# A change to a kernel

A Trainium2 kernel in Tile. Each change is traced through the code before it is run; then its result is given, and at the end why.

## The inputs

From the reference program:

~~~python
D_MODEL = 1024
BATCH = 1
SEQ = 256
DEPTH = 2
RET_HEADS = 4
RET_HEAD_DIM = 64
RET_WIDTH = RET_HEADS * RET_HEAD_DIM
RET_CHUNK = 128
SSM_GROUP_CH = 16
SSM_GROUPS = 16
SSM_WIDTH = SSM_GROUPS * SSM_GROUP_CH
SSM_STATE = 64
MLA_HEADS = 4
MLA_NOPE = 128
MLA_ROPE = 64
MLA_V = 128
MLA_QK = MLA_NOPE + MLA_ROPE
MLA_WIDTH = MLA_HEADS * MLA_V
MLA_Q_RANK = 256
MLA_KV_RANK = 128
ATTN_BLOCK = 128
D_MIX = RET_WIDTH + SSM_WIDTH + MLA_WIDTH
ROPE_DIM = 64
ROPE_BASE = 10000.0
D_FF = 3584
N_EXPERTS = 8
TOP_K = 2
MOE_BLOCK = 128
N_DENSE = (DEPTH + 1) // 2
N_MOE = DEPTH // 2
EPS = 1e-6
NEG_INF = -1e30
IN_SPLITS = (RET_WIDTH, RET_WIDTH, RET_WIDTH, RET_WIDTH, SSM_WIDTH, MLA_Q_RANK, MLA_KV_RANK, MLA_ROPE)
IN_COLS = sum(IN_SPLITS)
kernel_name = 'hybrid_retnet_s5_mla_moe_block'
~~~

The reference program's inputs, by name, type and shape:

~~~text
x: float32 [1, 256, 1024]
c: float32 [1, 1024]
positions: int32 [1, 256]
ada_w: float32 [2, 1024, 6144]
ada_b: float32 [2, 6144]
norm_pre_mix: float32 [2, 1024]
norm_post_mix: float32 [2, 1024]
norm_pre_ffn: float32 [2, 1024]
norm_post_ffn: float32 [2, 1024]
w_in: float32 [2, 1024, 1728]
ret_norm: float32 [2, 256]
ssm_a_re: float32 [2, 16, 64]
ssm_a_im: float32 [2, 16, 64]
ssm_b_re: float32 [2, 16, 64, 16]
ssm_b_im: float32 [2, 16, 64, 16]
ssm_c_re: float32 [2, 16, 16, 64]
ssm_c_im: float32 [2, 16, 16, 64]
ssm_d: float32 [2, 16, 16]
ssm_log_dt: float32 [2, 16]
ssm_glu_w: float32 [2, 256, 256]
ssm_glu_b: float32 [2, 256]
ssm_norm: float32 [2, 256]
mla_q_norm: float32 [2, 256]
mla_w_uq: float32 [2, 256, 768]
mla_kv_norm: float32 [2, 128]
mla_w_ukv: float32 [2, 128, 1024]
mla_norm: float32 [2, 512]
w_out: float32 [2, 1024, 1024]
ffn_w_gate: float32 [1, 1024, 3584]
ffn_w_up: float32 [1, 1024, 3584]
ffn_w_down: float32 [1, 3584, 1024]
moe_router: float32 [1, 1024, 8]
moe_w_gate: float32 [1, 8, 1024, 3584]
moe_w_up: float32 [1, 8, 1024, 3584]
moe_w_down: float32 [1, 8, 3584, 1024]
~~~

## The kernel

This version passes the check below. Parts that the changes do not touch are left out, as marked.

~~~python
import math
from contextlib import ExitStack
import numpy as np
import concourse.bass as bass
import concourse.tile as tile
from concourse import mybir
import concourse._compat as _compat
def _quiet(msg, *args, **kwargs):
    pass
_compat.warn_once_per_call_stack = _quiet
_compat.log.warn_once_per_call_stack = _quiet
F32 = mybir.dt.float32
F32R = mybir.dt.float32r
I32 = mybir.dt.int32
U32 = mybir.dt.uint32
AF = mybir.ActivationFunctionType
OP = mybir.AluOpType
AX = mybir.AxisListType
L = 2
D = 1024
DFF = 3584
NE = 8
EPS = 1e-6
IN_COLS = 1728
TWO_PI = 2.0 * math.pi
MAGIC = 1.5 * 2.0 ** 23
E32 = float(np.float32(math.e))
E_REST = math.log(math.e / E32)
def _parts_of_two_pi():
    out, rest = [], TWO_PI
    for _ in range(3):
        e = math.floor(math.log2(rest))
        q = 2.0 ** (e - 8)
        c = math.floor(rest / q) * q
        out.append(c)
        rest -= c
    out.append(float(np.float32(rest)))
    return out
PI_PARTS = _parts_of_two_pi()
C_ID, C_ONE, C_I32, C_E4, C_INV, C_MID, C_LT, C_IOTA, C_E8, C_MIX, C_CAUS, C_DEC = (
    0, 128, 256, 288, 292, 324, 324, 452, 580, 588, 588, 716)
C_END = C_DEC + 4 * 256
def shape_constants():
# ... lines 44 to 47 left out
    k[:, C_I32:C_I32 + 32] = np.tile(np.eye(32), (4, 1))
# ... lines 49 to 61 left out
PC_PRE_MIX, PC_PRE_FFN, PC_RET, PC_SSM, PC_QN, PC_KVN, PC_MLN, PC_GLB, PC_SSD, PC_ARE, PC_AIM, PC_LDT, PC_C, PC_N = (
    0, 16, 32, 36, 40, 44, 46, 54, 58, 62, 78, 94, 110, 118)
WIN = (('u', 1024, 256, 0, 8), ('m0', 1280, 448, 0, 4), ('m1', 1280, 448, 4, 8), ('q0', 0, 512, 0, 4),
       ('q1', 0, 512, 4, 8), ('v0', 512, 512, 0, 4), ('v1', 512, 512, 4, 8))
def lay_out(i):
    o = {'positions': i['positions'], 'k_const': shape_constants()}
    cols = lambda v: v.reshape(-1, 128).T
    pc = np.zeros((128, PC_N), np.float32)
    for off, v in ((PC_PRE_MIX, i['norm_pre_mix']), (PC_PRE_FFN, i['norm_pre_ffn']), (PC_RET, i['ret_norm']),
                   (PC_SSM, i['ssm_norm']), (PC_QN, i['mla_q_norm']), (PC_KVN, i['mla_kv_norm']),
# ... lines 72 to 74 left out
        v = cols(v)
        pc[:, off:off + v.shape[1]] = v
    o['k_par'] = pc
    s5 = np.zeros((L, 2, 64, 4, 8, 2, 16), np.float32)
    for j, v in enumerate((i['ssm_b_re'], i['ssm_b_im'])):
# ... lines 80 to 103 left out
    return {n: np.ascontiguousarray(v) for n, v in o.items()}
ORDER0 = ('xxBZxRZBBxMOxxZxxxNxONPxxxSPZZZZZZxxxMZZxxxxZxZxxxxxBZBBBBxOSSBZBxZMPxPxPZZZxMZZZxZZPZxZBx'
          'xxNxxxxSxPRMxxPxxxxOBBxSxPZRZSZSxPPMxZBxxBSxRZxPxONSxxBxxPBxxMxMxxxBSSOPBZMxPSxBxBxSxZxxBM'
          'RxSxxPMxRMBSxxxxRxMxBxOZxMxxMxxxxZBMSxBxRBSSMBOMBMMBBMxxMMBPORxS')
ORDER1 = ('PRxPRRBBxBBPBPPxxxOxSxxxxPxxPPxSPSRxBxxSxxOBxxBxPBRMBxxSPxxBBxxxSxORRPxMxxBBxxSSMxSMSMMORP'
          'BxPMMMSMBMBRBSMOBMMBxxBBxxBxxMOMPPRBPOOSxxx')
CST_PAD, ADP_PAD = 104, 48
class Null:
    def __getattr__(self, name):
        return self
    def __call__(self, *args, **kwargs):
        return self
    def __getitem__(self, key):
        return self
    def __iter__(self):
        return iter(())
    def __enter__(self):
        return self
    def __exit__(self, *args):
        return False
class Stream:
    def __init__(self, K, order=None):
        self.K, self.order, self.dry = K, order or [], order is None
        self.next, self.tiles, self.used = 0, {}, [0, 0, 0, 0]
    def pump(self):
        K = self.K
        while self.next < len(self.order):
            key, src, shapes, phase = self.order[self.next]
            if callable(src):
                if not K.places:
                    return
                src = src(K.places)
            free = [n > u for n, u in zip((K.NS, K.NSY, K.NSX if phase == K.phase else 0), self.used)]
            if True in free:
                where = free.index(True)
                t = (K.stg, K.stgy, K.stgx)[where].tile([128, 2048], F32, name="st")
            elif K.once:
                where, t = 3, K.once.pop()
            else:
                return
            self.used[where] += 1
            w = sum(k * n for k, n in shapes)
            K.nc.sync.dma_start(t[:, :w], src)
            views, o = [], 0
            for k, n in shapes:
                views.append(t[:, o:o + k * n].rearrange("p (k n) -> p k n", n=n))
                o += k * n
            self.tiles[key] = (views, where)
            self.next += 1
    def get(self, key, src, *shapes):
        if self.dry:
            self.order.append((key, src, shapes, self.K.phase))
            return [self.K.null] * len(shapes)
        self.pump()
        return self.tiles[key][0]
    def loaded(self, key):
        self.pump()
        return key in self.tiles
    def done(self, key):
        if self.dry:
            return
        self.used[self.tiles.pop(key)[1]] -= 1
        self.pump()
class Halves:
    def __init__(self, halves):
        self.halves = halves
    def __getitem__(self, i):
        n = self.halves[0].shape[1]
        return self.halves[i[1] // n][(i[0], i[1] % n) + i[2:]]
class Kernel:
    NS = 5
    NSX = NSY = 0
    stgx = stgy = once = None
    NH = 5
    NC = DFF // 512
    KINDS = 'sbbbbsss'
    TURNS = (0, 1, 2, 5, 3, 6, 4, 7)
    places = None
    def __init__(self, tc, a, dbg=None, order=None):
        self.a, self.dbg = a, dbg or {}
        self.null = Null()
        self.tc = tc if order is not None else self.null
        nc = self.nc = self.tc.nc
        self.T, self.V, self.S, self.G = nc.tensor, nc.vector, nc.scalar, nc.gpsimd
# ... lines 188 to 190 left out
        self.porder, self.wanted = [], set()
        if order is not None:
            order, self.porder = order
        self.stream = Stream(self, order)
    def dump(self, name, ap):
        if name in self.dbg:
            self.nc.sync.dma_start(self.a['dbg_' + name], ap)
    def bank(self, tag):
        return self.psum.tile([128, 512], F32, name=tag, bufs={'a': 4, 'b': 3, 'd': 1}[tag])
    def bg(self, n=1):
        for _ in range(n):
            if self.queue:
                self.queue.pop(0)()
    def split_half(self, raw, j, E=None):
        _, k, n = raw.shape
        k //= 2
        hi, lo = (self.spl.tile([128, 1024], F32R, name=name)[:, :k * n].rearrange("p (k n) -> p k n", n=n)
                  for name in ("wh", "wl"))
        src = raw[:, j * k:(j + 1) * k]
        self.S.copy(hi, src)
        (E or self.V).tensor_sub(lo, src, hi.bitcast(F32))
        return hi, lo
    def ahead(self, n=1, E=None):
        if self.stream.dry:
            return
        while n and self.pnext < 2 * len(self.porder):
            if self.plive >= self.NH or not self.stream.loaded(self.porder[self.pnext // 2]):
                return
            self.emit_split(E)
            n -= 1
    def emit_split(self, E=None):
        i, j = divmod(self.pnext, 2)
        key = self.porder[i]
        self.parts.setdefault(key, []).append(self.split_half(self.stream.tiles[key][0][0], j, E))
        self.plive += 1
        self.pnext += 1
        if j:
            self.stream.done(key)
    def want(self, key, src, k, n):
        if self.stream.dry and key not in self.wanted:
            self.wanted.add(key)
            self.stream.get(key, src, (k, n))
            self.porder.append(key)
    def w_piece(self, key, src, k, n):
        if self.stream.dry:
            self.want(key, src, k, n)
            return self.null, self.null
        self.stream.pump()
        while len(self.parts.get(key, ())) < 2:
            self.emit_split()
        return tuple(Halves(v) for v in zip(*self.parts[key]))
    def w_done(self, key, ahead=9):
        if self.stream.dry:
            return
        self.plive -= len(self.parts.pop(key))
        if ahead:
            self.ahead(ahead)
    def w_half(self, key, ahead=9):
        if self.stream.dry:
            return
        self.parts[key].pop(0)
        self.plive -= 1
        if ahead:
            self.ahead(ahead)
    def rpow(self, out, src, scale, n):
        self.V.tensor_scalar(out, src, scale, EPS, op0=OP.mult, op1=OP.add)
        self.G.tensor_tensor(out, out, self.mhalf[:, :n], op=OP.pow)
    def rsq2(self, ss):
        self.V.scalar_tensor_tensor(ss[:, 0:1], ss[:, 0:1], EPS, ss[:, 1:2], op0=OP.add, op1=OP.add)
        self.G.tensor_tensor(ss[:, 0:1], ss[:, 0:1], self.mhalf[:, :1], op=OP.pow)
    def wkt(self, shape, name, dt=F32, bufs=None):
        b = 4
        for n in shape[1:]:
            b *= n
        if b > 8192:
            raise ValueError(name)
        for lim, tag in ((4096, "h8"), (2048, "f4"), (1024, "f2"), (512, "f1")):
            if b > lim:
                t = self.wk.tile([128, 2 * lim // 4], dt, name=name, tag=tag, bufs=self.SLOTS[tag])
                return self.shaped(t, shape)
        return self.wk.tile(shape, dt, name=name, bufs=bufs or 1)
    def shaped(self, t, shape):
        w = 1
        for n in shape[1:]:
            w *= n
        v = t[:shape[0], :w]
        if len(shape) == 3:
            v = v.rearrange("p (a b) -> p a b", a=shape[1])
        elif len(shape) == 4:
            v = v.rearrange("p (a b c) -> p a b c", a=shape[1], b=shape[2])
        elif len(shape) == 5:
            v = v.rearrange("p (a b c d) -> p a b c d", a=shape[1], b=shape[2], c=shape[3])
        return v
    def setup(self):
        nc, a, cst = self.nc, self.a, self.cst
        cst.tile([128, CST_PAD], F32, name="cpad")
        self.adp.tile([128, ADP_PAD], F32, name="apad")
        kc = self.kc = cst.tile([128, C_MIX], F32, name="kc")
        self.km = self.adp.tile([128, C_END - C_MIX], F32, name="km")
        pc = self.pc = cst.tile([128, PC_N], F32, name="pc")
        nc.sync.dma_start(pc, a['k_par'])
        nc.sync.dma_start(kc[:, :C_MID], a['k_const'][:, :C_MID])
        pos = self.pos = self.adp.tile([128, 2], I32, name="pos")
        nc.scalar.dma_start(pos, a['positions'].rearrange("o (t p) -> p (o t)", p=128))
        self.load_layer(0, nc.scalar)
        self.x = cst.tile([128, 2, D], F32, name="x")
        self.rs = [cst.tile([128, 2], F32, name=f"rs{t}") for t in range(2)]
        self.dg = [self.adp.tile([128, 128], F32, name=f"dg{t}") for t in range(2)]
        nc.scalar.dma_start(self.x, a['x'])
        self.router = self.adp.tile([128, 8, 8], F32, name="router")
        self.ident = kc[:, C_ID:C_ID + 128]
        self.ones = kc[:, C_ONE:C_ONE + 128]
        self.mhalf = cst.tile([128, 8], F32, name="mhalf")
        self.G.memset(self.mhalf, -0.5)
        self.ebase = cst.tile([128, 8], F32, name="ebase")
        self.G.memset(self.ebase, E32)
        cs = cst.tile([128, 8], F32, name="cs")
        self.S.activation(cs, pc[:, PC_C:PC_C + 8], AF.Silu)
        self.c32 = self.adp.tile([128, 8, 32], F32, name="c32")
        self.V.tensor_copy(self.c32, cs[:, :, None].to_broadcast([128, 8, 32]))
        self.ldt = pc[:, PC_LDT:PC_LDT + 16]
    def setup_late(self):
        nc, a = self.nc, self.a
        nc.scalar.dma_start(self.kc[:, C_MID:], a['k_const'][:, C_MID:C_MIX])
        nc.scalar.dma_start(self.km, a['k_const'][:, C_MIX:])
        nc.scalar.dma_start(self.router.rearrange("p k e -> p (k e)"), a['router'])
    def rope_tables(self):
        cst, kc, pos = self.cst, self.kc, self.pos
        posf = self.adp.tile([128, 2], F32, name="posf")
# ... lines 320 to 325 left out
        self.cos2 = self.adp.tile([128, 2, 2, 32], F32, name="cos2")
        self.sin2 = self.adp.tile([128, 2, 2, 32], F32, name="sin2")
# ... lines 328 to 333 left out
    def sincos(self, x, n, sn, cs):
        V = self.V
# ... lines 336 to 348 left out
    def pexp(self, out, x, tmp, n):
        self.G.tensor_tensor(out, self.ebase[:, :n], x, op=OP.pow)
        self.V.tensor_scalar(tmp, x, E_REST, 1.0, op0=OP.mult, op1=OP.add)
        self.V.tensor_mul(out, out, tmp)
    def load_layer(self, l, q):
        t = self.P[l] = self.s5p.tile([128, 4, 8, 32], F32, name="s5par")
        q.dma_start(t.rearrange("p a g h -> p (a g h)"), self.a['k_s5'][l])
    def load_bias(self, l, u):
        t = self.b4[l, u] = self.adp.tile([128, 512], F32, name="b4", bufs=2)
        self.nc.gpsimd.dma_start(t, self.a['ada_b'][l, u][:, None, :].to_broadcast([4, 32, 512]))
    def ada_steps(self, l, u):
        state = {}
        gs = slice(64 * (u - 1), 64 * u)
        def piece(k):
            def f():
                if k == 0:
                    state['p'] = self.bank("d")
                    if u == 0:
                        self.m4 = self.adp.tile([128, 512], F32, name="m4")
# ... lines 368 to 375 left out
                for g in range(4):
                    self.T.matmul(state['p'][32 * g:32 * g + 32, :], self.c32[:, k, :],
                                  st[:, 0, g * 512:(g + 1) * 512], start=(k == 0), stop=(k == 7),
                                  skip_group_check=True)
                self.stream.done(key)
            return f
        def total():
            r = state['r'] = self.b4.pop((l, u))
            self.V.tensor_add(r, state['p'], r)
            if u:
                self.V.tensor_mul(r[gs], r[gs], self.m4[gs])
        def fin():
# ... lines 388 to 393 left out
            def rowb(g0, name):
                t = (self.adp if name == 'Gm' else self.cst).tile([128, 1024], F32, name=name)
                d = self.dram.tile([2, 512], F32, name="rowd")
                self.nc.gpsimd.dma_start(d, r[32 * g0:32 * g0 + 64:32, :])
                self.nc.gpsimd.dma_start(t, d.rearrange("a (o n) -> o (a n)", o=1).to_broadcast([128, 1024]))
                return t
            def put(key, g0, gain):
                t = self.cst.tile([128, 8], F32, name=key, bufs=2)
                tv, src = t.rearrange("p (g i) -> p g i", g=2), pcs[:, g0:g0 + 2]
                if gain is None:
                    self.V.tensor_copy(tv, src)
                else:
                    gn = self.pc[:, gain + 8 * l:gain + 8 * l + 8].rearrange("p (g i) -> p g i", g=2)
                    self.V.scalar_tensor_tensor(tv, src, 1.0, gn, op0=OP.add, op1=OP.mult)
                self.mod[l, key] = t
            if u == 0:
                put('Bm', 0, None)
                put('Am', 2, PC_PRE_MIX)
            elif u == 1:
                self.mod[l, 'Gm'] = rowb(0, "Gm")
                put('Bf', 2, None)
            else:
                put('Af', 0, PC_PRE_FFN)
                self.mod[l, 'Gf'] = rowb(2, "Gf")
                if l == L - 1:
                    self.fold_router(l)
        return [piece(i) for i in range(8)] + [total, fin]
    def s5_prep(self, l, E, E2, E3):
        V, T, S, P = self.V, self.T, self.S, self.P[l]
        tl = lambda shape, name: self.s5p.tile(shape, F32, name=name)
        par = self.pc[:, PC_ARE:PC_ARE + 32].rearrange("p (c l g) -> p l c g", c=2, l=2)[:, l]
        n8 = lambda name, n=1: tl([128, n, 8], "s5" + name)
        bc = lambda v, n: v[:, None].to_broadcast([128, n] + list(v.shape[1:]))
        dt, pr, r, tmp = n8("dt"), n8("pr", 2), n8("r"), n8("tmp")
        self.pexp(dt[:, 0], self.ldt[:, 8 * l:8 * l + 8], tmp[:, 0], 8)
        V.tensor_mul(pr, par, dt.to_broadcast([128, 2, 8]))
        self.pexp(r[:, 0], pr[:, 0], tmp[:, 0], 8)
        yield
        Q = tl([128, 5, 3, 2, 8], "Q")
        LP = Q[:, :, 1:3, 0]
        V.memset(Q[:, 4], 0.0)
        V.memset(Q[:, 4, 1], 1.0)
        pw = lambda k: Q[:, 4 - k]
        self.sincos(pr[:, 1], 8, pw(1)[:, 2, 1], pw(1)[:, 1, 1])
        V.tensor_mul(pw(1)[:, 1:3, 0], pw(1)[:, 1:3, 1], r.to_broadcast([128, 2, 8]))
        V.tensor_scalar(pw(1)[:, 0], pw(1)[:, 2], -1.0, None, op0=OP.mult)
        def cmul(o, x, y, q):
            V.tensor_mul(q[0], bc(x[:, 1], 2), y[:, 1:3])
            V.tensor_mul(q[1], bc(x[:, 2], 2), y[:, 0:2])
            V.tensor_add(o[:, 1:3], q[0], q[1])
            V.tensor_scalar(o[:, 0], o[:, 2], -1.0, None, op0=OP.mult)
# ... lines 445 to 473 left out
        BB = tl([128, 2, 8, 128], "BB")
        sq4 = lambda: (tl([128, 4, 4, 32], "q1"), tl([128, 4, 4, 32], "q2"))
        for c in range(2):
            for g4 in range(2):
                gs = slice(4 * g4, 4 * g4 + 4)
                pre = self.s5p.tile([128, 4, 4, 32], F32, name="pre", tag="s5x")
# ... lines 480 to 490 left out
        CZ = tl([128, 2, 5, 8, 32], "CZ")
# ... lines 492 to 507 left out
        TT = tl([128, 2, 4, 32], "TT")
# ... lines 509 to 521 left out
        W = tl([128, 2, 8, 64], "W")
# ... lines 523 to 542 left out
        R4 = self.s5p.tile([128, 8, 64], F32, name="R4", tag="s5x")
# ... lines 544 to 546 left out
    def norm(self, t, diag=True):
        ss = self.rs[t]
        sq = [self.wkt([128, 512], "nsq") for _ in range(2)]
        for h in range(2):
            self.S.activation(sq[h], self.x[:, t, h * 512:(h + 1) * 512], AF.Square, scale=D ** -0.5,
                              accum_out=ss[:, h:h + 1])
        self.rsq2(ss)
        if diag:
            self.V.tensor_scalar(self.dg[t], self.ident, ss[:, 0:1], None, op0=OP.mult)
    def turn_x(self, t, k4):
        p = self.bank("a")
        for k in range(4):
            kk = 4 * k4 + k
            self.T.matmul(p[:, k * 128:(k + 1) * 128], self.x[:, t, kk * 128:(kk + 1) * 128], self.dg[t],
                          start=True, stop=True)
        return p
    def gain_x(self, p, k4, A, B):
        hf = self.wkt([128, 4, 128], "hf")
        for k in range(4):
            kk = 4 * k4 + k
            src, a, b = p[:, k * 128:(k + 1) * 128], A[:, kk:kk + 1], B[:, kk:kk + 1]
            if k4:
                self.V.tensor_scalar(hf[:, k], src, a, b, op0=OP.mult, op1=OP.add)
            else:
                self.S.activation(hf[:, k], src, AF.Identity, bias=b, scale=a)
        return hf
    def parts_of_h(self):
        return self.wkt([128, 8, 256], "hh", F32R), self.wkt([128, 8, 256], "hl", F32R)
    def turn_h(self, t, A, B):
        ps = [self.turn_x(t, k4) for k4 in range(2)]
        return [self.gain_x(ps[k4], k4, A, B) for k4 in range(2)]
    def split_h(self, t, hf, parts):
        hh, hl = parts
        ts = slice(t * 128, (t + 1) * 128)
        for k4 in range(2):
            ks = slice(4 * k4, 4 * k4 + 4)
            self.S.copy(hh[:, ks, ts], hf[k4])
            self.V.tensor_sub(hl[:, ks, ts], hf[k4], hh[:, ks, ts].bitcast(F32))
    def enter(self, parts, A, B):
        self.end_post()
        hf = self.turn_h(0, A, B)
        yield
        self.end_norm()
        self.split_h(0, hf, parts)
        yield
        self.split_h(1, self.turn_h(1, A, B), parts)
    def end_post(self):
        if self.tail:
            self.drain(self.post(1, *self.tail))
    def end_norm(self, diag=True):
        if self.tail:
            self.norm(1, diag)
        self.tail = None
    def mm3(self, out, xh, xl, wh, wl, start, stop):
        self.T.matmul(out, xh, wh, start=start, stop=False, skip_group_check=True)
        self.T.matmul(out, xh, wl, start=False, stop=False, skip_group_check=True)
        self.T.matmul(out, xl, wh, start=False, stop=stop, skip_group_check=True)
    def rope(self, out, src, t, nh, tmp):
        V = self.V
        c = self.cos2[:, t][:, None].to_broadcast([128, nh, 2, 32])
        s = self.sin2[:, t][:, None]
        V.tensor_mul(out, src, c)
        for h in range(2):
            V.tensor_mul(tmp[:, :, h], src[:, :, 1 - h], s[:, :, h].to_broadcast([128, nh, 32]))
        V.tensor_add(out, out, tmp)
    def post(self, t, ys, gate, room=None):
        V, S = self.V, self.S
        ss = self.wkt([128, 2], f"pss{t}")
        hs = [slice(h * 512, (h + 1) * 512) for h in range(2)]
        temp = lambda i, name, h: room[i][:, hs[h]] if room else self.wkt([128, 512], name)
        yg = []
        for h in range(2):
            S.activation(temp(0, "psq", h), ys[h], AF.Square, scale=D ** -0.5, accum_out=ss[:, h:h + 1])
        for h in range(2):
            yg.append(temp(1, "pyg", h))
            V.tensor_mul(yg[h], ys[h], gate[:, hs[h]])
            if h == 0:
                self.rsq2(ss)
        for h in range(2):
            xs = self.x[:, t, hs[h]]
            V.scalar_tensor_tensor(xs, yg[h], ss[:, 0:1], xs, op0=OP.mult, op1=OP.add)
            yield
    def cat_parts(self, k0, srcs, gains, t=None):
        ts = slice(0, 256) if t is None else slice(t * 128, (t + 1) * 128)
        for k, (src, gain) in enumerate(zip(srcs, gains), k0):
            self.S.activation(self.ch[:, k, ts], src, AF.Copy, scale=gain)
        for k, (src, gain) in enumerate(zip(srcs, gains), k0):
            self.V.scalar_tensor_tensor(self.cl[:, k, ts], src, gain, self.ch[:, k, ts].bitcast(F32),
                                        op0=OP.mult, op1=OP.subtract)
    def mixer(self, l, order, chains):
        self.m = {}
        if l:
            self.want(('win', l, 'u'), self.a['win_u'][l], 8, 256)
        g = dict(P=self.ch_proj(l), S=self.ch_s5(l), M=self.ch_mla(l), R=self.ch_ret(l), O=self.ch_out(l),
                 B=self.ch_bg(), x=self.ch_ahead())
        g.update(chains)
        for c in order:
            next(g[c], None)
        left = list(chains) + list('PSMRBO')
        while left:
            left = [c for c in left if next(g[c], self) is not self]
    def ch_start(self):
        for t in range(2):
            self.norm(t)
            yield
        self.rope_tables()
        yield
        self.setup_late()
    def ch_bg(self):
        while len(self.queue) > self.keep:
            self.bg()
            yield
    def ch_ahead(self):
        while True:
            self.ahead(2)
            yield
    def proj_piece(self, l, i, ps):
        hh, hl = self.m['h']
        name, _, width, k0, k1 = WIN[i]
        key = ('win', l, name)
        wh, wl = self.w_piece(key, self.a['win_' + name][l], k1 - k0, width)
        for t in range(2):
            for k in range(k0, k1):
                s = slice(t * 128, (t + 1) * 128)
                self.mm3(ps[t][:, :width], hh[:, k, s], hl[:, k, s], wh[:, k % 4], wl[:, k % 4], k == 0, k == 7)
        self.w_done(key, 0)
    def ch_proj(self, l):
        V, S, T, G, wkt, m = self.V, self.S, self.T, self.G, self.wkt, self.m
# ... lines 675 to 739 left out
        V, S, T, wkt, m = self.V, self.S, self.T, self.wkt, self.m
# ... lines 741 to 773 left out
        st = wkt([128, 2, 8, 64], "st5")
# ... lines 775 to 842 left out
    def trade(self):
        self.c_s5.close()
        self.stgy = self.c_all.enter_context(self.tc.tile_pool(name="stgy", bufs=4, side="right"))
        self.NSY = 4
    def get_ukv(self, l):
        m = self.m
        if 'ukv' not in m:
            ukv, glu = self.stream.get(('ukv', l), self.a['ukv'][l], (1, 1024), (2, 256))
            m['ukv'], m['ukv_uses'] = (ukv[:, 0], glu), 2
        return m['ukv']
    def ukv_done(self, l):
        self.m['ukv_uses'] -= 1
        if not self.m['ukv_uses']:
            self.stream.done(('ukv', l))
    def ch_mla(self, l):
        V, S, T, wkt, m, kc = self.V, self.S, self.T, self.wkt, self.m, self.kc
# ... lines 859 to 993 left out
        V, S, T, wkt, m, kc = self.V, self.S, self.T, self.wkt, self.m, self.kc
# ... lines 995 to 1058 left out
        def part(k4, h, w, t):
            wh, wl = w
            s = slice(t * 128, (t + 1) * 128)
            for k in range(4 * k4, 4 * k4 + 4):
                self.mm3(ps[t][h], self.ch[:, k, s], self.cl[:, k, s], wh[:, k % 4], wl[:, k % 4],
                         k == 0, k == 7)
        def get(k4, h):
            return self.w_piece(('wout', l, k4, h), self.a['w_out'][l, k4, h], 4, 512)
# ... lines 1067 to 1086 left out
    def ffn_args(self, name, c, i, e=0):
        src = self.a[name]
        if e:
            at = lambda places: src[bass.ds(places[e], 1), c, i].rearrange("o p w -> (o p) w")
        else:
            at = src[0, c, i]
        return (('ffn', name, e, c, i), at, 4, 512)
    def raw_piece(self, name, c, i, e):
        key, src, k, n = self.ffn_args(name, c, i, e)
        return key, self.stream.get(key, src, (k, n))[0]
    def ffn_piece(self, name, c, i, e=0):
        p = self.ffn_args(name, c, i, e)
        return (p[0],) + tuple(self.w_piece(*p))
    def ffn_dense(self, l, side=None):
        V, S, T = self.V, self.S, self.T
# ... lines 1102 to 1108 left out
        ys = []
        NC = self.NC
        hT = {}
        def adv(n):
            for _ in range(n):
                if side is not None:
                    next(side, None)
# ... lines 1116 to 1132 left out
        def down_part(c, i, w, t, f):
            th, tlo = hT[c]
            s = slice(t * 128, (t + 1) * 128)
            self.mm3(ys[t][i], th[:, f, s], tlo[:, f, s], w[0][:, f], w[1][:, f], c == 0 and f == 0,
                     c == NC - 1 and f == 3)
        def down(c):
            for i in range(2):
                key, wh, wl = self.ffn_piece('fd', c, i)
                for f in range(4):
                    for t in range(2):
                        down_part(c, i, (wh, wl), t, f)
                    if f == 1:
                        self.w_half(key)
                self.w_done(key)
            hT.pop(c)
# ... lines 1148 to 1186 left out
    def fold_router(self, l):
        A, B = self.mod[l, 'Af'], self.mod[l, 'Bf']
        self.rw = self.cst.tile([128, 8, 8], F32, name="rw")
        self.rb = self.cst.tile([128, 8], F32, name="rb")
        t = self.wkt([128, 8, 8], "rbt")
        s = self.wkt([128, 8], "rbs")
        for o, m in ((self.rw, A), (t, B)):
            self.V.tensor_mul(o, self.router, m[:, :, None].to_broadcast([128, 8, 8]))
        self.V.tensor_reduce(s, t.rearrange("p k e -> p e k"), axis=AX.X, op=OP.add)
        p = self.bank("d")
        self.T.matmul(p[:, :8], self.ones, s, start=True, stop=True)
        self.V.tensor_copy(self.rb, p[:, :8])
    def route(self, A, B):
        V, S, T, G, kc, wkt = self.V, self.S, self.T, self.G, self.kc, self.wkt
        self.xnh = wkt([128, 2, D], "xnh", F32R)
        self.xnl = wkt([128, 2, D], "xnl", F32R)
        self.acc = wkt([128, 2, D], "acc")
        pl = self.bank("b")
        lg = wkt([128, 2, 8], "lg")
        def turned(t):
            hf = []
            for k4 in range(2):
# ... lines 1209 to 1213 left out
                v = p.rearrange("p (k t) -> p k t", k=4)
                if t and k4:
                    V.tensor_copy(hf[1], v)
                else:
                    S.copy(hf[k4], v)
            return hf
        def logits(t, hf):
            for kk in range(8):
                T.matmul(pl[:, t * 8:(t + 1) * 8], hf[kk // 4][:, kk % 4], self.rw[:, kk],
                         start=(kk == 0), stop=(kk == 7))
        def scaled(t):
            V.scalar_tensor_tensor(lg[:, t], pl[:, t * 8:(t + 1) * 8], self.rs[t][:, 0:1], self.rb,
                                   op0=OP.mult, op1=OP.add)
        def parts(t):
            r = self.rs[t][:, 0:1]
            S.activation(self.xnh[:, t], self.x[:, t], AF.Copy, scale=r)
            V.scalar_tensor_tensor(self.xnl[:, t], self.x[:, t], r, self.xnh[:, t].bitcast(F32),
                                   op0=OP.mult, op1=OP.subtract)
# ... lines 1232 to 1234 left out
        hf.append(turned(1))
        self.end_norm(False)
        self.ahead(1)
        parts(1)
# ... lines 1239 to 1254 left out
        M = wkt([128, 2, 8], "rM", F32R)
# ... lines 1256 to 1261 left out
        T.matmul(p[:, 0:8], lt, M[:, 0], start=True, stop=True)
        T.matmul(p[:, 8:16], ones, M[:, 0], start=True, stop=False)
        T.matmul(p[:, 8:16], lt, M[:, 1], start=False, stop=True)
        E = wkt([128, 6, 8], "rE")
        pm, wt, cnt = E[:, 2:4], E[:, 4:6], E[:, 1]
# ... lines 1267 to 1269 left out
        R = self.R = wkt([128, 7, 9], "rR")
# ... lines 1271 to 1273 left out
        p = self.bank("b")
        T.matmul(p[:, :8], ones, M[:, 0], start=True, stop=False)
        T.matmul(p[:, :8], ones, M[:, 1], start=False, stop=True)
        V.tensor_copy(cnt, p[:, :8])
        d = wkt([128, 2], "rd")
# ... lines 1279 to 1295 left out
        P = wkt([128, 8, 8], "rP")
# ... lines 1297 to 1300 left out
        RR = wkt([128, 6, 8, 8], "rRR")
# ... lines 1302 to 1305 left out
        for i, slots in ((0, 64.0), (1, 128.0), (5, 64.0), (8, 192.0)):
# ... lines 1307 to 1309 left out
    def know_places(self):
        if not self.stream.dry:
            sp = [mybir.EngineType.SP]
            self.places = [0] + [self.nc.values_load(self.ri[0:1, i:i + 1], engines=sp, min_val=0, max_val=NE - 1)
                                 for i in range(1, NE)]
            self.stream.pump()
    def onehots(self, at, n, w):
        g = self.wkt([128, 2, 256], "gm", F32R)
        iota = self.kc[:, C_IOTA:C_IOTA + w]
        for t in range(2):
            self.V.tensor_tensor(g[:, t, :n * w].rearrange("p (j s) -> p j s", j=n),
                                 iota[:, None].to_broadcast([128, n, w]),
                                 at[:, t, :, None].to_broadcast([128, n, w]), op=OP.is_equal)
        return g
    def gather(self, g, w, A, B, X, ahead=0):
        V, S, T = self.V, self.S, self.T
        hf = {}
        def first(d2):
            h = hf[d2] = X[0][:, 2 * d2:2 * d2 + 2] if len(X) == 1 else self.wkt([128, 2, 256], "hf")
            ps = [self.bank("a"), self.bank("a")]
            for dd in range(2):
# ... lines 1331 to 1341 left out
        def second(d2):
            h = hf.pop(d2)[:, :, :w]
            if len(X) == 2:
                hi, lo = (x[:, 2 * d2:2 * d2 + 2, :w] for x in X)
                S.copy(hi, h)
                V.tensor_sub(lo, h, hi.bitcast(F32))
# ... lines 1348 to 1355 left out
    def slot_side(self, g, j, w0, w1):
        T, S = self.T, self.S
        gs = [g[:, t, j * 128:(j + 1) * 128].bitcast(F32) for t in range(2)]
        p = self.bank("a")
        for t in range(2):
            T.transpose(p[:, t * 128:(t + 1) * 128], gs[t], self.ident)
        T.matmul(p[:, 256:257], gs[0], w0, start=True, stop=False)
        T.matmul(p[:, 256:257], gs[1], w1, start=False, stop=True)
        gt = self.wkt([128, 256], "gt", F32R)
        ws = self.wkt([128, 1], "ws", bufs=3)
        S.copy(gt, p[:, :256])
        S.copy(ws, p[:, 256:257])
        return gt, ws
    def half_up(self, p, X, wh, wl, i, half):
        for k in range(4):
            xh, xl = (x[:, 4 * i + k] for x in X)
            self.mm3(p, xh, xl, wh[:, k], wl[:, k], i == 0 and k == 0,
                     i == 1 and k == 3)
            if k == 1:
                half()
    def raw_up(self, p, x, w, i):
        for k in range(4):
            for t in range(2):
                self.T.matmul(p[64 * t:64 * t + 64, :256], x[:, 4 * i + k], w[:, k, 256 * t:256 * t + 256],
                              start=(i == 0 and k == 0), stop=(i == 1 and k == 3), skip_group_check=True)
    def raw_turn(self, h):
        p = self.bank("a")
        for j in range(2):
            self.T.transpose(p[:, j * 128:(j + 1) * 128], h[:, j * 128:(j + 1) * 128], self.ident)
        ht = self.wkt([128, 2, 128], "hts", bufs=2)
        self.S.copy(ht, p[:, :256].rearrange("p (j n) -> p j n", j=2))
        return ht
    def raw_down(self, y, ht, ws, first, last):
        for f in range(4):
            s = slice(64 * (f // 2), 64 * (f // 2) + 64)
            for i in range(2):
                self.T.matmul(y[64 * i:64 * i + 64, :], ht[:, f % 2, s], ws[i][:, f], start=(first and f == 0),
                              stop=(last and f == 3), skip_group_check=True)
    def turn(self, h):
        p = self.bank("a")
        for f in range(4):
            self.T.transpose(p[:, f * 128:(f + 1) * 128], h[:, f * 128:(f + 1) * 128], self.ident)
        th = self.wkt([128, 4, 128], "th", F32R)
        tl = self.wkt([128, 4, 128], "tl", F32R)
        pv = p.rearrange("p (f t) -> p f t", f=4)
        self.S.copy(th, pv)
        self.V.tensor_sub(tl, pv, th.bitcast(F32))
        return th, tl
    def half_down(self, y, ht, wh, wl, first, last, half):
        for f in range(4):
            self.mm3(y, ht[0][:, f], ht[1][:, f], wh[:, f], wl[:, f], first and f == 0, last and f == 3)
            if f == 1:
                half()
    def y_parts(self, y, ws):
        yh = self.wkt([128, 512], "yh", F32R)
        yl = self.wkt([128, 512], "yl", F32R)
        self.S.activation(yh, y, AF.Copy, scale=ws[:, 0:1])
        self.V.scalar_tensor_tensor(yl, y, ws[:, 0:1], yh.bitcast(F32), op0=OP.mult, op1=OP.subtract)
        return yh, yl
    def scatter(self, yp, gt, h, first=False, rs=slice(0, 128)):
        def step(t):
            def f():
                p = self.bank("a")
                for i in range(2):
                    self.T.matmul(p, gt[rs, t * 128:(t + 1) * 128], yp[i][rs], start=(i == 0), stop=(i == 1))
                a = self.acc[:, t, h * 512:(h + 1) * 512]
                if first:
                    self.V.tensor_copy(a, p)
                else:
                    self.V.tensor_add(a, a, p)
            return f
        return [step(t) for t in range(2)]
    def moe(self, l):
        V, S, T = self.V, self.S, self.T
        A, B = self.mod[l, 'Af'], self.mod[l, 'Bf']
        route = self.route(A, B)
        next(route)
        NC = self.NC
        small = lambda r: self.KINDS[r] == 's'
        order = self.TURNS
        xg, gts, ys, over = {}, {}, {}, []
        def big_x(r, n):
            X = [self.wkt([128, 8, 256], name, F32R) for name in ("xgh", "xgl")]
            for j in range(n):
                xg[r + j] = [x[:, :, j * 128:(j + 1) * 128] for x in X]
            return self.gather(self.onehots(self.pm[:, :, r:r + n], n, 128), n * 128, A, B, X)
        def small_x(r, n):
            if r:
                x = self.wk.tile([128, 8, n * 64], F32, name="xs")
            else:
                x = self.acc.rearrange("p t d -> p (t d)")[:, :512].rearrange("p (k n) -> p k n", k=8)
            for j in range(n):
                xg[r + j] = x[:, :, j * 64:(j + 1) * 64]
            return self.gather(self.onehots(self.pm[:, :, r:r + n], n, 64), n * 64, A, B, [x])
        def side(r):
            n, w = (2, 64) if small(r) else (1, 128)
            g = self.onehots(self.pm[:, :, r:r + 1].to_broadcast([128, 2, n]), n, w)
            gts[r] = self.slot_side(g, 0, self.wt[:, 0, r:r + 1], self.wt[:, 1, r:r + 1])
        def up(name, r, c, ahead=9):
            p = self.bank("a")
            for i in range(2):
                if small(r):
                    key, w = self.raw_piece(name, c, i, r)
                    self.raw_up(p, xg[r], w, i)
                    self.stream.done(key)
                else:
                    key, wh, wl = self.ffn_piece(name, c, i, r)
                    self.half_up(p, xg[r], wh, wl, i, lambda: self.w_half(key))
                    self.w_done(key)
            return p
        self.drain(small_x(0, 1))
        gens = {}
        def advance(name, make):
            def f():
                if name not in gens:
                    gens[name] = make()
                next(gens[name], None)
            return f
        work = {(0, 0): [lambda: self.drain(route)],
                (0, 1): [lambda: over.extend(self.overflow_list()), self.know_places],
                (0, 2): [advance('s', lambda: small_x(5, 3))] * 3, (0, 3): [advance('s', lambda: small_x(5, 3))] * 3}
        for r in order:
            work.setdefault((r, 5 if r != order[0] else 6), []).append(lambda r=r: side(r))
        for at, b in ((0, 1), (5, 3)):
            for c in (4, 5) if at == 0 else (2, 3):
                work.setdefault((at, c), []).extend([advance(b, lambda b=b: big_x(b, 2))] * 3)
        turns = [(r, c) for r in order for c in range(NC)]
        prev, pend, last = None, [], len(turns) - 1
        banks = {}
        free = 'b' + 'dbbb' + 'b' + 'db' + 'b' + 'db' + 'b'
        i = 0
        for r in order:
            n = 1 if small(r) else 2
            banks[r], i = free[i:i + n], i + n
        def scattered(r):
            gt, ws = gts[r]
            if small(r):
                yp = self.y_parts(ys[r][0], ws)
                for h in range(2):
                    pend.extend(self.scatter(yp, gt, h, r == 0, slice(64 * h, 64 * h + 64)))
        for n in range(len(turns) + 1):
            cur = turns[n] if n <= last else None
            todo = list(work.get(cur, ()))
            if cur:
                r, c = cur
                w = 256 if small(r) else 512
                pg = up('mg', r, c)
                sg = self.wkt([128, 512], "sg")[:, :w]
                S.activation(sg, pg[:, :w], AF.Silu)
            if pend:
                pend.pop(0)()
            elif todo:
                todo.pop(0)()
            if prev is not None:
                pr, pc, ph = prev
                ht = (self.raw_turn if small(pr) else self.turn)(ph)
            if cur:
                pu = up('mu', r, c)
                h = self.wkt([128, 512], "h")[:, :w]
                V.tensor_mul(h, sg, pu[:, :w])
                if small(r) and c == NC - 1 and n < last:
                    self.ahead(4)
            for _ in range(2):
                if pend:
                    pend.pop(0)()
            for f in todo:
                f()
            if prev is not None:
                if pc == 0:
                    ys[pr] = [self.bank(t) for t in banks[pr]]
                if small(pr):
                    ps = [self.raw_piece('md', pc, i, pr) for i in range(2)]
                    self.raw_down(ys[pr][0], ht, [w for _, w in ps], pc == 0, pc == NC - 1)
                    for key, _ in ps:
                        self.stream.done(key)
                else:
                    for i in range(2):
                        key, wh, wl = self.ffn_piece('md', pc, i, pr)
                        self.half_down(ys[pr][i], ht, wh, wl, pc == 0, pc == NC - 1, lambda: self.w_half(key))
                        self.w_done(key)
                        if pc == NC - 1:
                            gt, ws = gts[pr]
                            pend.extend(self.scatter(self.y_parts(ys[pr][i], ws), gt, i))
                if pc == NC - 1:
                    scattered(pr)
                    for d in (xg, gts, ys):
                        d.pop(pr)
            if cur:
                prev = (r, c, h)
        while pend:
            pend.pop(0)()
        self.overflow(A, B, *over)
        o = self.a['out'].rearrange("o (t p) d -> p (o t) d", p=128)
        room = [self.wkt([128, 2, D], name) for name in ("psq", "pyg")]
        for t in range(2):
            hs = [slice(h * 512, (h + 1) * 512) for h in range(2)]
            post = self.post(t, [self.acc[:, t, h] for h in hs], self.mod[l, 'Gf'], [r[:, t] for r in room])
            for h, _ in zip(hs, post):
                self.nc.sync.dma_start(o[:, t, h], self.x[:, t, h])
        self.dump(f'xf{l}', self.x.rearrange("p t n -> p (t n)"))
    def overflow_list(self):
        V, wkt = self.V, self.wkt
        over, cum, sel = wkt([128, 9], "over"), wkt([128, 9], "cum"), wkt([128, 9], "osel")
        lst = wkt([128, 5], "olst")
        ni = wkt([128, 1], "oni", I32)
        V.tensor_tensor(over, self.cnt, self.R[:, 6], op=OP.is_gt)
        V.tensor_tensor_scan(cum, self.ones[:, 0:9], over, 0.0, op0=OP.mult, op1=OP.add)
        V.memset(lst, 0.0)
        for i in range(4):
            V.scalar_tensor_tensor(sel, cum, float(i + 1), over, op0=OP.is_equal, op1=OP.mult)
            V.tensor_mul(sel, sel, self.kc[:, C_IOTA:C_IOTA + 9])
            V.tensor_reduce(lst[:, i:i + 1], sel, axis=AX.X, op=OP.add)
        V.tensor_copy(ni, cum[:, 8:9])
        return lst, ni
    def overflow(self, A, B, lst, ni):
        V, S, T, nc, wkt = self.V, self.S, self.T, self.nc, self.wkt
        NC = DFF // 512
        e9 = self.kc[:, C_IOTA:C_IOTA + 9]
        if self.stream.dry:
            return
        n = nc.values_load(ni[0:1, 0:1], min_val=0, max_val=4)
        with self.tc.For_i(0, n):
            oh, o7 = wkt([128, 9], "ooh"), wkt([128, 7], "oo7")
            o79 = wkt([128, 7, 9], "oo79")
            V.tensor_scalar(oh, e9, lst[:, 0:1], None, op0=OP.is_equal)
            V.tensor_mul(o79, self.R, oh[:, None].to_broadcast([128, 7, 9]))
            V.tensor_reduce(o7, o79, axis=AX.X, op=OP.add)
            ei = wkt([128, 1], "oei", I32)
            V.tensor_copy(ei, o7[:, 0:1])
            e = nc.values_load(ei[0:1, 0:1], engines=[mybir.EngineType.SP], min_val=0, max_val=NE - 1)
            pe, we = wkt([128, 2], "ope"), o7[:, 4:6]
            V.tensor_scalar(pe, o7[:, 2:4], o7[:, 6:7], None, op0=OP.subtract)
            g = wkt([128, 2, 256], "gm", F32R)
            for t in range(2):
                V.tensor_scalar(g[:, t, 0:128], self.kc[:, C_IOTA:C_IOTA + 128], pe[:, t:t + 1], None,
                                op0=OP.is_equal)
            X = [wkt([128, 8, 256], name, F32R)[:, :, :128] for name in ("xgh", "xgl")]
            self.drain(self.gather(g, 128, A, B, X))
            gt, ws = self.slot_side(g, 0, we[:, 0:1], we[:, 1:2])
            def piece(name, c, i, k, n):
                raw = self.stg.tile([128, 2048], F32, name="st")
                nc.sync.dma_start(raw, self.a[name][bass.ds(e, 1), c, i].rearrange("o p w -> (o p) w"))
                raw = raw.rearrange("p (k n) -> p k n", n=n)
                return (Halves(v) for v in zip(*(self.split_half(raw, j) for j in range(2))))
            y = [self.bank("b"), self.bank("b")]
            none = lambda: None
            for c in range(NC):
                ps = []
                for w in ('mg', 'mu'):
                    p = self.bank("a")
                    for i in range(2):
                        wh, wl = piece(w, c, i, 4, 512)
                        self.half_up(p, X, wh, wl, i, none)
                    ps.append(p)
                sg, h = wkt([128, 512], "sg"), wkt([128, 512], "h")
                S.activation(sg, ps[0], AF.Silu)
                V.tensor_mul(h, sg, ps[1])
                ht = self.turn(h)
                for i in range(2):
                    wh, wl = piece('md', c, i, 4, 512)
                    self.half_down(y[i], ht, wh, wl, c == 0, c == NC - 1, none)
            for i in range(2):
                for f in self.scatter(self.y_parts(y[i], ws), gt, i):
                    f()
            V.tensor_copy(oh[:, 0:4], lst[:, 1:5])
            V.tensor_copy(lst[:, 0:4], oh[:, 0:4])
    def drain(self, gen):
        for _ in gen:
            pass
    def pools(self, ctx, wk_slots, nsx=0):
        self.SLOTS = wk_slots
        tc = self.tc
        self.wk = ctx.enter_context(tc.tile_pool(name="wk", bufs=1, reuse_waits="tile"))
        for tag, n in (("h8", 2048), ("f4", 1024), ("f2", 512), ("f1", 256)):
            if wk_slots[tag]:
                self.wk.tile([128, n], F32, name=tag + "0", tag=tag, bufs=wk_slots[tag])
        self.NSX = nsx
        if nsx:
            self.stgx = ctx.enter_context(tc.tile_pool(name="stgx", bufs=nsx, reuse_waits="tile"))
    def run(self, upto=9):
        tc = self.tc
        with ExitStack() as ctx:
            pool = lambda **k: ctx.enter_context(tc.tile_pool(**k))
# ... lines 1639 to 1643 left out
            ctx.enter_context(tc.manual_schedule())
            self.P, self.mod, self.s5, self.b4 = {}, {}, {}, {}
            self.tail = None
            self.c_all, self.c_s5 = ctx, ctx.enter_context(ExitStack())
            self.s5p = self.c_s5.enter_context(tc.tile_pool(name="s5p", bufs=1, side="right"))
            with ExitStack() as c5:
                self.adp = c5.enter_context(tc.tile_pool(name="adp", bufs=1))
# ... lines 1651 to 1678 left out
    def first_layer(self, upto):
# ... lines 1680 to 1688 left out
        if upto in (12, 34):
            self.NC = 2
        self.phase += 1
        with ExitStack() as c1:
# ... lines 1693 to 1700 left out
def build(tc, a, dbg=None, upto=9):
    dry = Kernel(tc, a, dbg)
    dry.run(upto)
    K = Kernel(tc, a, dbg, (dry.stream.order, dry.porder))
    K.run(upto)
    return K
def kernel(**inputs):
    import concourse.bacc as bacc
    from concourse.bass_utils import run_bass_kernel_spmd
    nc = bacc.Bacc("TRN2", target_bir_lowering=False, num_devices=1)
    arrays, a = {}, {}
    for name, v in lay_out({n: np.asarray(v) for n, v in inputs.items()}).items():
        arrays[f"in_{name}"] = v
        a[name] = nc.dram_tensor(f"in_{name}", v.shape, mybir.dt.from_np(v.dtype), kind="ExternalInput").ap()
    a['out'] = nc.dram_tensor("out_x", (1, 256, D), F32, kind="ExternalOutput").ap()
# ... lines 1716 to 1720 left out
~~~

## The check

Each version is built for the chip and then run in the instruction-level simulator with its race detector on. The run must end, and the outputs must be finite and agree with the reference within bounds. A version can fail by a data race, a semaphore race, a deadlock, NaN or inf, wrong values, a read of memory that it has not written, or a refusal by the build. The simulator fills memory that was never written with NaN and refuses most reads of bytes that still belong to an earlier tile. Tile gives a tile its slot at its first write; tiles of one tag take their slots in the order in which the code first writes them, while other ready work may be reordered; a deadlock over slots is found when the kernel is built. The race detector takes semaphore waits and drains, with what follows from them, as order. Queue order serves between TensorE's matmuls and transposes, except in the row-tile case below; on another engine it does not order a compute instruction's write after an earlier compute instruction's read, whatever the distance. It also counts as data races, when nothing orders them, two engines on one PSUM bank and 32-partition quadrant, reads included; two matmuls from different row tiles of one tiling mode into one bank and quadrant; and two Pool instructions in which different Q7 cores both read or both write the same 16 partitions, the cores being counted from each operand's start partition. A wait on an engine's compute instruction covers its earlier compute instructions. Most reads of SBUF or PSUM bytes last written under another tensor's name are refused, padding included.

## Change 1, to the kernel above

~~~diff
--- before.py
+++ after.py
@@ -134,6 +134,8 @@
                     return
                 src = src(K.places)
             free = [n > u for n, u in zip((K.NS, K.NSY, K.NSX if phase == K.phase else 0), self.used)]
+            if self.next >= len(self.order) - 2:
+                free[0] = False
             if True in free:
                 where = free.index(True)
                 t = (K.stg, K.stgy, K.stgx)[where].tile([128, 2048], F32, name="st")
@@ -1509,6 +1511,15 @@
             if prev is not None:
                 pr, pc, ph = prev
                 ht = (self.raw_turn if small(pr) else self.turn)(ph)
+                if not cur:
+                    while pend:
+                        pend.pop(0)()
+                    self.overflow(A, B, *over)
+                    sums = [[self.bank("a"), self.bank("a")], [self.bank("a"), self.bank("d")]]
+                    for t in range(2):
+                        for i in range(2):
+                            T.matmul(sums[t][i], self.ident, self.acc[:, t, i * 512:(i + 1) * 512], start=True,
+                                     stop=False, skip_group_check=True)
             if cur:
                 pu = up('mu', r, c)
                 h = self.wkt([128, 512], "h")[:, :w]
@@ -1536,20 +1547,26 @@
                         if pc == NC - 1:
                             gt, ws = gts[pr]
                             pend.extend(self.scatter(self.y_parts(ys[pr][i], ws), gt, i))
-                if pc == NC - 1:
+                if pc == NC - 1 and not cur:
+                    gt, ws = gts[pr]
+                    yp = self.y_parts(ys[pr][0], ws)
+                    for t in range(2):
+                        for i in range(2):
+                            rs = slice(64 * i, 64 * i + 64)
+                            for k in range(2):
+                                T.matmul(sums[t][i], gt[rs, t * 128:(t + 1) * 128], yp[k][rs], start=False,
+                                         stop=(k == 1), skip_group_check=True)
+                elif pc == NC - 1:
                     scattered(pr)
                     for d in (xg, gts, ys):
                         d.pop(pr)
             if cur:
                 prev = (r, c, h)
-        while pend:
-            pend.pop(0)()
-        self.overflow(A, B, *over)
         o = self.a['out'].rearrange("o (t p) d -> p (o t) d", p=128)
         room = [self.wkt([128, 2, D], name) for name in ("psq", "pyg")]
         for t in range(2):
             hs = [slice(h * 512, (h + 1) * 512) for h in range(2)]
-            post = self.post(t, [self.acc[:, t, h] for h in hs], self.mod[l, 'Gf'], [r[:, t] for r in room])
+            post = self.post(t, sums[t], self.mod[l, 'Gf'], [r[:, t] for r in room])
             for h, _ in zip(hs, post):
                 self.nc.sync.dma_start(o[:, t, h], self.x[:, t, h])
         self.dump(f'xf{l}', self.x.rearrange("p t n -> p (t n)"))
~~~

### Trace

1. The diff, hunk by hunk.
- `pump`: for the last two entries of `order`, `free[0] = False`, so the `stg` pool is not offered to them.
- `moe`, after `raw_turn` in the trip with `cur` None: drains `pend`, runs `self.overflow`, takes banks a, a, a, d as `sums`, and writes `acc` into them through `self.ident`.
- `moe`, at the end of the last expert: `y_parts`, then eight matmuls into `sums`, instead of `scattered` and the three pops.
- After the loop, the `pend` drain and the old `overflow` call go, and `post` reads `sums[t]`.

2. Which trip is it? `TURNS` ends in 7 and `KINDS[7]` is 's'. `turns` holds 8*7 = 56 pairs, so `last` is 55, and n = 56 gives `cur = None` with `prev = (7, 6, h)`. A tuple such as (0, 0) is truthy, so `not cur` holds there alone. At n = 56, `todo` is empty. `over` was filled at (0, 1). `sums` is bound before its use in the same trip, and in the dry pass it holds `Null` objects. The dry `overflow` returns at `if self.stream.dry`. Names resolve in both passes.

3. Which stream entries are the last two? The last `stream.get` calls of the dry pass are `self.raw_piece('md', pc, i, pr) for i in range(2)` at n = 56, and nothing is appended later in `moe`. At the real n = 56 every earlier piece is done: `mu` at (7, 6) in `up`, and the `md` pair of (7, 5) at the end of n = 55. So `stg` has no live stream tile when `overflow` asks for `self.stg.tile(..., name="st")`. Without the hunk the two `md` pieces could sit in `stg` through the loop, though that would not fill five.

4. Can the restriction starve `get`, which would raise a KeyError? Both pieces must be resident together. `trade` sets `NSY = 4`, entered on `c_all`, and `NSX` may add more. By n = 56 all other users of those slots have called `done`, which pumps, so two of four are free. A stall of these two holds back nothing, since they are the tail of the list. The call of `trade` itself is in left-out lines. Closed by `self.NSY = 4`.

5. Banks. `free` is 'b','db','bb','b','db','b','db','b' for experts 0, 1, 2, 5, 3, 6, 4, 7. So `ys[7]` is one b and `ys[4]` is d plus b. At n = 56 `ys[7]` is open, holding six partial sums. `overflow` asks for two b: b has three, and the others (experts 6 and 4) were last read by their `y_parts`, long before. 2 + 1 = 3 fits.
   Tag d: `ys[4][0]` was read by `y_parts` at the end of expert 4, so the ident matmul may take it.
   Tag a: the `raw_turn` bank is released by its copy into `ht`, the drained scatters and `overflow` release theirs, then `sums` takes three of four, and no later line takes an a. No cycle over banks is visible.

6. Does the loop disturb `ys[7]`? A start flag clears bits by 2 KiB bank and quadrants, as the Trainium skill's PSUM page states. The overflow matmuls go to other banks, and so do the ident matmuls. `raw_down` afterwards has `first` False (pc = 6), and the bits of its bank are still set, so it adds. Closed.

7. SBUF slots held across the loop are new. `ht` is [128, 2, 128] fp32 = 1024 bytes, which exceeds 512, so `wkt` gives tag f1 and ignores `bufs=2`. `gts[7]`'s `gt` is also 1024 bytes, f1. `overflow` calls `slot_side`, whose `gt` is a third f1. All three are live at once: `ht` and `gt` are read after the loop. Before the change, both were dead by then and one f1 was needed. The passing code needs two f1 at once, more for overlap. `SLOTS["f1"]` is set in left-out lines of `first_layer` and `run`; with two slots the build would find a deadlock, with three it fits. This stays open and the printed lines do not decide it.
   `ws` has `bufs=3`, and two are live. `hf`, `gm`, `sg`, `h`, `th`, `tl`, `yh`, `yl` are f2 (2048 bytes); `ph` was last read by `raw_turn`, so f2 carries no additional tile. The h8 set is unchanged: xnh, xnl, acc, then xgh and xgl, then `room` after the loop. `xs` has its own tag.
   `wh`/`wl`: all big experts are finished, so `plive` is 0.

8. Operands of the seeding matmul: `self.ident` is fp32 in SBUF [128, 128], `self.acc[...]` fp32 [128, 512], output one bank. That gives ident.T @ acc = acc, with all 512 columns and 128 partitions written with `start=True`. The accumulate uses `gt[rs, t*128:(t+1)*128]` and `yp[k][rs]`, both F32R, 64 rows at partition 0 or 64, the same slices `scatter` used. `raw_down` put half i of the columns on partitions 64i to 64i+63, and `rs` with i goes to `sums[t][i]`. The indices agree with the old `acc[:, t, h*512:...]`. Seeding through the PE is the form which the PSUM page names for a non-zero seed.

9. Row tiles: does a 64-row matmul for i = 1 (partition 64) race the 128-row ident matmul in one bank? Queue order between different row tiles of one tiling mode in one bank and quadrant is not to be relied on. But `yp` comes from ScalarE and VectorE reads of `ys[7][0]`, which wait on `raw_down`, issued on TensorE after the ident matmuls. The accumulate waits on `yp`, so it follows them by semaphores. Within a bank only one row tile appears in the accumulate: i = 0 takes rows 0 to 63 and i = 1 rows 64 to 127, in different banks. Not a race.

10. Order of `acc`: the drained `pend` and the loop's `scatter` add into it on VectorE, and the ident matmul reads afterwards as a tracked dependency. Expert 7 no longer touches `acc`. `pend` is empty after the loop, as the last branch adds nothing, so the removed drain loses no work. `d.pop` is skipped harmlessly.

11. `post` with PSUM: ScalarE squares `ys[h]`, and VectorE multiplies `ys[h]` (one PSUM input) by the SBUF `gate`. Both engines read one bank; Tile serialises engines on one bank within a tensor, and `y_parts` relies on the same tracking. Outputs go to fp32 SBUF `room`. The `sums` groups end with `stop=(k == 1)`. Legal.

12. DMA across the loop: the two `md` loads may be in flight when the loop begins. They target stgy or stgx tiles which nothing else takes, and `raw_down` depends on them. The register-addressed sources were fixed when issued. Nothing visible leaves them unordered.

13. Weighing. No certain fault appears in the printed lines. The one open risk is the f1 count of step 7, which would be a build-time deadlock. The riskiest new access is the accumulate of different row height onto the ident seed, closed by `yp = self.y_parts(ys[pr][0], ws)`, which puts the semaphore chain between them. The forecast is a pass, with deadlock as the main alternative.

Verdict before the run: it passes the check (chance of passing: 72 in 100).

### Result

The version passed the check. It also gave the right result on a Trainium2 chip.

## Why change 1 passed

A near version deadlocked:

~~~text
DeadlockException: Deadlock detected!
Tile st_12010 (needed by I-11901, BassTileLoopBlock from kernel.py::1592) is waiting for a slot of tag 'st' (without tag= or offset=, a tile's tag is its name) of pool 'stg' (bufs=5); only 1 of that tag's slots is held (by st_11781), but this control-flow block can't start until as many are free as its body uses.
If the tiles on a line above must be live at the same time, raise bufs= for their tag or give some of them another tag.
  line 1731, in kernel: with tile.TileContext(nc) as tc:
~~~

From that version to this one:

~~~diff
--- before.py
+++ after.py
@@ -135,4 +135,6 @@
                 src = src(K.places)
             free = [n > u for n, u in zip((K.NS, K.NSY, K.NSX if phase == K.phase else 0), self.used)]
+            if self.next >= len(self.order) - 2:
+                free[0] = False
             if True in free:
                 where = free.index(True)
~~~

The weak place is `self.overflow(A, B, *over)`, which now runs before the last `raw_down`, with the final `md` pieces still unconsumed. Inside its `For_i`, `piece` takes `self.stg.tile([128, 2048], F32, name="st")` 42 times per trip (`NC` is 7, six pieces each), so the body uses all of `stg`'s five `st` slots.

The near version's message gives the rule that decides the case: the control-flow block "can't start until as many are free as its body uses". There a single slot, held by `st_11781`, was enough for the deadlock. That tile is likely one of the two last `md` pieces: `pump` offers `stg` first, and their reader `raw_down` comes after the loop in the code. The loop waits for the slot, and the slot's release waits behind the loop.

The lines that differ, `if self.next >= len(self.order) - 2:` and `free[0] = False`, keep exactly the last two stream entries out of `stg`. Earlier pieces have called `done` by the final trip, so the loop finds `stg` empty.

In the passing kernel before the change, `overflow` ran after every `raw_down`, which protected it. The seed is sound too: it passes through TensorE with `start=True`, the form the Trainium skill's PSUM page names for a non-zero seed.

The trace in hindsight. The forecast was right, but the risk that mattered was waved off. Step 3 decided it in part: it rightly finds no live stream tile in `stg` when the loop asks. Its words "though that would not fill five" are false as a reason for safety: five need not be filled, since the body uses all five and the message shows one held slot blocking the block.

Step 7's open f1 doubt is settled for the build: `ht`, `gts[7]`'s `gt` and the loop's `gt` fitted, though the slot count is in left-out lines. Step 4's doubt over `trade` rested on left-out lines as well; the pass shows that both pieces found slots. The bank count of step 5, two b banks for the loop beside `ys[7]`, stands.

To carry over. When a Tile loop is moved ahead of the reader of tiles already loaded, count for each tag how many slots its body takes for tiles first written in it, and whether that many are free at loop entry; here one held `st` slot out of five was enough to deadlock.
